# A change to a kernel

A Trainium2 kernel in Tile for eight cores. Each change is traced through the code before it is run; then its result is given, and at the end why.

## The inputs

From the reference program:

~~~python
D_MODEL = 1024
BATCH = 1
SEQ = 1024
DEPTH = 1
GRID_W = 64
CTX_LEN = 256
N_MIXERS = 2
A_HEADS = 4
A_DK = 128
A_DV = 256
N_DIR = 2
CHUNK = 64
D_FF = 2816
EPS = 1e-6
A_PROJ = 2 * A_HEADS * A_DK + A_HEADS * A_DV + D_MODEL + 2 * N_DIR * A_HEADS
N_A = sum(1 for i in range(DEPTH) if i % N_MIXERS == 0)
N_B = DEPTH - N_A
kernel_name = "hybrid_mlstm_shortconv_convglu_prefix_dit"
_drawn_inputs = setup_float32
def setup_float32(seed: int = 0) -> dict:
    key = jax.random.key(0)
    ks = jax.random.split(key, 24)
    nrm = lambda k, s, sc: jax.random.normal(k, s, jnp.float32) * sc
    D = D_MODEL
    b_i = nrm(ks[10], (N_A, N_DIR, A_HEADS), 0.1)
    b_f = jnp.linspace(3.0, 6.0, A_HEADS, dtype=jnp.float32) + nrm(ks[11], (N_A, N_DIR, A_HEADS), 0.1)
    a_b_gate = jnp.stack([b_i, b_f], axis=1).reshape(N_A, 2 * N_DIR * A_HEADS)
    return {
        "x": nrm(ks[0], (BATCH, SEQ, D), 1.0),
        "c": nrm(ks[1], (BATCH, D), 1.0),
        "ctx": nrm(ks[2], (BATCH, CTX_LEN, D), 1.0),
        "c_ctx": nrm(ks[3], (D,), 1.0),
        "w_mod": nrm(ks[4], (DEPTH, D, 6 * D), 0.5 * D ** -0.5),
        "b_mod": nrm(ks[5], (DEPTH, 6 * D), 0.02),
        "g_mix": 1.0 + nrm(ks[6], (DEPTH, D), 0.05),
        "g_ffn": 1.0 + nrm(ks[7], (DEPTH, D), 0.05),
        "a_w_in": nrm(ks[8], (N_A, D, A_PROJ), D ** -0.5),
        "a_b_gate": a_b_gate,
        "a_head_gain": 1.0 + nrm(ks[9], (N_A, A_HEADS * A_DV), 0.05),
        "a_w_out": nrm(ks[12], (N_A, A_HEADS * A_DV, D), (A_HEADS * A_DV) ** -0.5),
        "b_w_in": nrm(ks[13], (N_B, D, 3 * D), D ** -0.5),
        "b_w_conv": nrm(ks[14], (N_B, 3, D), 3 ** -0.5),
        "b_w_out": nrm(ks[15], (N_B, D, D), D ** -0.5),
        "f_w_up": nrm(ks[16], (DEPTH, D, 2 * D_FF), D ** -0.5),
        "f_w_conv": nrm(ks[17], (DEPTH, 3, D_FF), 3 ** -0.5),
        "f_b_conv": nrm(ks[18], (DEPTH, D_FF), 0.02),
        "f_w_down": nrm(ks[19], (DEPTH, D_FF, D), D_FF ** -0.5),
        "g_final": 1.0 + nrm(ks[20], (D,), 0.05),
    }
def setup_float32(seed=0):
    import zlib
    import numpy as np
    out = dict(_drawn_inputs(seed))
    spreads = {}
    factors = {'g_ffn': 3.643, 'a_head_gain': 6.609, 'f_b_conv': 8.0}
    for name, (base, spread) in spreads.items():
        noise = np.random.default_rng([zlib.crc32(name.encode()), seed]).standard_normal(out[name].shape)
        drawn = base * np.exp(spread * noise) if base else spread * noise
        out[name] = __import__('jax').numpy.asarray(drawn.astype(out[name].dtype))
    for name, factor in factors.items():
        out[name] = (out[name] * factor).astype(out[name].dtype)
    return out
def setup_inputs():
    return {k: jnp.asarray(v).astype(jnp.bfloat16) for k, v in setup_float32(0).items()}
~~~

## The kernel

This version passes the check below. Parts that the changes do not touch are left out, as marked.

~~~python
import numpy as np
import concourse.bass as bass
from concourse import mybir
from concourse.replica_groups import get_cc_xor_peer_info
BF = mybir.dt.bfloat16
F32 = mybir.dt.float32
ALU = mybir.AluOpType
ACT = mybir.ActivationFunctionType
AX = mybir.AxisListType
P = 128
D = 1024
KD = 8
DFF = 2816
NF = 22
EPS = 1e-6
GROUPS = [list(range(8))]
BIG = 1.0e30
def input_shard_spec():
    return {}
def kernel(tc, ins, outs):
    nc = tc.nc
    out = outs[0]
    pid = nc.partition_id()
# ... lines 24 to 30 left out
    w_out = ins["a_w_out"][0]
# ... lines 32 to 52 left out
    with ExitStack() as es:
# ... lines 54 to 57 left out
        es1 = ExitStack()
# ... lines 59 to 61 left out
        def psb(shape, dt=F32):
            return pp.tile(shape, dt, name="ps", tag="ps")
        def pss(shape, dt=F32):
            return pg.tile(shape, dt, name="pss", tag="pss")
        ET = mybir.EngineType
        order_a = tc.manual_schedule(engines={ET.PE, ET.DVE, ET.Activation, ET.SP})
        order_a.__enter__()
        crow = e1.tile([16, P], BF, name="crow")
# ... lines 70 to 72 left out
        wm1 = e1.tile([P, KD, 256], BF, name="wm1")
        nc.sync.dma_start(out=wm1[:], in_=w_mod[:, bass.ds(pid * 256, 256)].rearrange("(k p) c -> p k c", p=P))
        identb = cp.tile([P, P], BF, name="identb")
        nc.scalar.dma_start(out=identb[:], in_=eye_d[:])
        xl = e1.tile([P, 4, D], BF, name="xl")
        for c in range(4):
            nc.sync.dma_start(out=xl[:, c, :], in_=x[bass.ds(half * 512 + c * P, P), :])
        xc = e1.tile([P, 2, D], BF, name="xc")
        onesf = cp.tile([P, P], F32, name="onesf")
        nc.vector.memset(onesf[:], 1.0)
        nones = cp.tile([4, P], F32, name="nones")
        nc.vector.memset(nones[:], -1.0)
        onesb = cp.tile([P, P], BF, name="onesb")
        nc.vector.memset(onesb[:], 1.0)
        zf = cp.tile([P, 8], F32, name="zf")
        nc.vector.memset(zf[:], 0.0)
        lf = ep.tile([P, 2, 8], F32, name="lf")
        nc.vector.memset(lf[:], 0.0)
        off = ep.tile([P, 2, 8], F32, name="off")
        nc.vector.memset(off[:], 0.0)
        epst = cp.tile([P, 2], F32, name="epst")
        nc.vector.memset(epst[:, 0:1], D * EPS)
        nc.vector.memset(epst[:, 1:2], EPS)
        negbig = cp.tile([2, 512], F32, name="negbig")
        nc.vector.memset(negbig[:], -BIG)
        vrow2 = ep.tile([56, P], BF, name="vrow2")
        nc.scalar.dma_start(out=vrow2[0:48, :], in_=b_mod[0].rearrange("(j p) -> j p", p=P))
        nc.scalar.dma_start(out=vrow2[48:56, :], in_=ins["g_mix"][0].rearrange("(f p) -> f p", p=P))
        ctab = cp.tile([P, 4], F32, name="ctab")
        nc.gpsimd.dma_start(out=ctab[:], in_=tab_d[bass.ds(pid, 1), :].broadcast_to([P, 4]))
        bgt = ep.tile([P, 16], BF, name="bgt")
        nc.gpsimd.dma_start(out=bgt[:], in_=ins["a_b_gate"][0:1, :].broadcast_to([P, 16]))
        selt = cp.tile([2, 2, P], F32, name="selt")
        nc.gpsimd.dma_start(out=selt[:].rearrange("p a b -> p (a b)"), in_=sel_d[:])
        identf_t = cp.tile([P, P], F32, name="identf_t")
        nc.vector.tensor_copy(out=identf_t[:], in_=identb[:])
        identf = identf_t[:]
        def warm(t, n, w=512):
            for _ in range(n):
                nc.tensor.matmul(t[:, 0:w], lhsT=identb[:], rhs=wm1[:, 0:2, :].rearrange("p a b -> p (a b)")[:, 0:w], start=True, stop=True)
        cth = e1.tile([16, P], F32, name="cth")
# ... lines 114 to 116 left out
        csl = e1.tile([16, P], BF, name="csl")
# ... lines 118 to 120 left out
        scT = ep.tile([P, 2, KD], BF, name="scT")
# ... lines 122 to 126 left out
        m1c = e1.tile([P, 2, 2], F32, name="m1c")
# ... lines 128 to 130 left out
        m1 = e1.tile([4, P], F32, name="m1")
        nc.vector.tensor_copy(out=m1[:], in_=psr[:])
        m1all = e1.tile([4, 8, P], F32, name="m1all")
        with tc.collective(replica_groups=GROUPS, shared_outs=[m1all[:]], sems=1, stream="m1") as cc:
            (recv,) = cc.sems
            inc = cc.remote_dma_broadcast_einops(m1all[:], m1[:], remote_sem=recv, repeat="R p f -> S p R f")
            cc.wait_inc(recv, inc, acquire=[m1all[:]])
        wg = ep.tile([P, KD, 16], BF, name="wg")
        nc.vector.tensor_copy(out=xc[0:1, 0, 0:1], in_=m1[0:1, 0:1])
# ... lines 140 to 142 left out
        wkv = ep.tile([P, KD, 384], BF, name="wkv")
        nc.sync.dma_start(out=wkv[:, :, 0:128], in_=w_in[:, bass.ds(head * 128 + 512, 128)].rearrange("(k p) c -> p k c", p=P))
        nc.sync.dma_start(out=wkv[:, :, 128:384], in_=w_in[:, bass.ds(head * 256 + 1024, 256)].rearrange("(k p) c -> p k c", p=P))
        cstf = cp.tile([P, 4, P], F32, name="cstf")
        nc.sync.dma_start(out=cstf[:].rearrange("p a b -> p (a b)"), in_=cst_d[:])
        wq = ep.tile([P, KD, 128], BF, name="wq")
        nc.sync.dma_start(out=wq[:], in_=w_in[:, bass.ds(head * 128, 128)].rearrange("(k p) c -> p k c", p=P))
        wm2 = ep.tile([P, KD, 512], BF, name="wm2")
        nc.sync.dma_start(out=wm2[:], in_=w_mod[:, bass.ds(pid * 512 + 2048, 512)].rearrange("(k p) c -> p k c", p=P))
        wo = ep.tile([P, KD, 256], BF, name="wo")
        nc.sync.dma_start(out=wo[:], in_=w_in[:, bass.ds(head * 256 + 2048, 256)].rearrange("(k p) c -> p k c", p=P))
        gainB = ep.tile([P, 256], BF, name="gainB")
        nc.sync.dma_start(out=gainB[:], in_=ins["a_head_gain"][0:1, bass.ds(head * 256, 256)].broadcast_to([P, 256]))
        wout = wp.tile([P, KD, D], BF, name="wout")
        nc.sync.dma_start(out=wout[:, 0:4, :], in_=w_out[0:512, :].rearrange("(k p) c -> p k c", p=P))
        vrow = ep.tile([104, P], BF, name="vrow")
# ... lines 159 to 162 left out
        xo = ep.tile([P, D], BF, name="xo")
# ... lines 164 to 166 left out
        GRP = [(0, 4), (4, 8), (8, 12), (12, 16), (16, 20), (20, 22)]
        wup, wupg, wupv = [], [], []
        for gi, (a, b) in enumerate(GRP):
            wu = wp.tile([P, 2 * KD, (b - a) * P], BF, name=f"wu{gi}")
            wup.append(wu)
            wupg.append(wu[:, 0:KD, :])
            wupv.append(wu[:, KD:2 * KD, :])
        def load_up(gi):
            a, b = GRP[gi]
            nc.sync.dma_start(out=wupg[gi], in_=w_up[:, a * P:b * P].rearrange("(k p) c -> p k c", p=P))
            nc.sync.dma_start(out=wupv[gi], in_=w_up[:, DFF + a * P:DFF + b * P].rearrange("(k p) c -> p k c", p=P))
        ss = e1.tile([P, 6], F32, name="ss")
        junk = e1.tile([P, D], BF, name="junk")
        junk2 = e1.tile([P, D], BF, name="junk2")
        junk3 = e1.tile([P, D], BF, name="junk3")
        rs = e1.tile([P, 6], F32, name="rs")
        xn = e1.tile([P, 6, D], BF, name="xn")
        src = [xl[:, 0, :], xl[:, 1, :], xl[:, 2, :], xl[:, 3, :], xc[:, 0, :], xc[:, 1, :]]
        def sq_act(i):
            nc.scalar.activation(junk[:], src[i], ACT.Square, accum_out=ss[:, i:i + 1])
        def sq_dve(i):
            nc.vector.scalar_tensor_tensor(junk2[:], src[i], 1.0, src[i], ALU.mult, ALU.mult, accum_out=ss[:, i:i + 1])
        def rstd(a, b):
            nc.scalar.activation(rs[:, a:b], ss[:, a:b], ACT.Ln, bias=epst[:, 0:1])
            nc.scalar.activation(rs[:, a:b], rs[:, a:b], ACT.Exp, scale=-0.5)
        def norm(i):
            nc.vector.tensor_scalar(xn[:, i, :], src[i], rs[:, i:i + 1], 32.0, ALU.mult, ALU.mult)
        hxT = ep.tile([P, KD, 768], BF, name="hxT")
        psv2 = pss([P, 56], BF)
        nc.tensor.transpose(psv2[:], vrow2[:], identb[0:56, 0:56])
        vec2 = cp.tile([P, 56], F32, name="vec2")
        nc.vector.tensor_copy(out=vec2[:], in_=psv2[:])
        jk = pss([P, 512])
        warm(jk, 4)
        pts = [psb([P, 2, 512], BF) for _ in range(4)]
        ptc = [psb([P, 4, 256], BF) for _ in range(2)]
        def tr(c):
            for k in range(KD):
                if c < 4:
                    nc.tensor.transpose(pts[k // 2][:, k % 2, c * P:(c + 1) * P], xn[:, c, k * P:(k + 1) * P], identb[:])
                else:
                    nc.tensor.transpose(ptc[k // 4][:, k % 4, (c - 4) * P:(c - 3) * P], xn[:, c, k * P:(k + 1) * P], identb[:])
        sq_act(0)
        rstd(0, 1)
        sq_dve(1)
        norm(0)
        tr(0)
        warm(jk, 1)
        sq_act(2)
        rstd(1, 3)
        sq_dve(3)
        norm(1)
        norm(2)
        tr(1)
        warm(jk, 1)
        tr(2)
        sq_act(4)
        rstd(3, 5)
        norm(3)
        norm(4)
        tr(3)
        sq_act(5)
        rstd(5, 6)
        ps = pss([P, 8, 2, 2])
        for r in range(8):
            nc.tensor.transpose(ps[:, r, :, :].rearrange("p i j -> p (i j)"), m1all[:, r, :], identf[0:4, 0:4])
        mod1 = cp.tile([P, 16, 2], F32, name="mod1")
        nc.vector.tensor_tensor(mod1[:].rearrange("p (r j) i -> p r j i", j=2), ps[:].rearrange("p r i j -> p r j i"), vec2[:, 0:16].rearrange("p (r j) -> p r j", j=2).unsqueeze(3).to_broadcast([P, 8, 2, 2]), ALU.add)
        A1 = cp.tile([P, 2, KD], F32, name="A1")
        for i in range(2):
            nc.vector.scalar_tensor_tensor(A1[:, i, :], mod1[:, 8:16, i], 1.0, vec2[:, 48:56], ALU.add, ALU.mult)
        bgh = ep.tile([P, 4], BF, name="bgh")
        nc.vector.tensor_copy(out=bgh[:], in_=bgt[:].rearrange("p (j h) -> p j h", h=4)[:, :, bass.ds(head, 1)].rearrange("p j h -> p (j h)"))
        norm(5)
        jk3 = pss([P, 512])
        tr(4)
        tr(5)
        warm(jk3, 3)
        def ev_act(o, i, k, v):
            nc.scalar.activation(o, i, ACT.Identity, bias=mod1[:, k, v:v + 1], scale=A1[:, v, k:k + 1])
        def ev_dve(o, i, k, v):
            nc.vector.tensor_scalar(o, i, A1[:, v, k:k + 1], mod1[:, k, v:v + 1], ALU.mult, ALU.add)
        for k in range(KD):
            (ev_act if k // 2 in (0, 2) else ev_dve)(hxT[:, k, 0:512], pts[k // 2][:, k % 2, :], k, 0)
        for k in range(KD):
            (ev_act if k < 4 else ev_dve)(hxT[:, k, 512:768], ptc[k // 4][:, k % 4, :], k, 1)
        es2.close()
        e2 = es1.enter_context(tc.sbuf_pool(name="e2", bufs=1, reuse_waits="tile"))
        e3 = es1.enter_context(tc.sbuf_pool(name="e3", bufs=2, reuse_waits="tile"))
        Ks = ep.tile([P, 6, P], BF, name="Ks")
        Vs = ep.tile([P, 6, 257], BF, name="Vs")
        nc.gpsimd.memset(Vs[:, :, 256:257], 1.0)
        maskm = e2.tile([P, 2, P], BF, name="maskm")
        nc.gpsimd.tensor_copy(out=maskm[:], in_=cstf[:, 2:4, :])
        pks = {}
        def kv(i, ks=range(KD)):
            if i not in pks:
                pks[i] = psb([P, 384])
            for k in ks:
                nc.tensor.matmul(pks[i][:], lhsT=hxT[:, k, i * P:(i + 1) * P], rhs=wkv[:, k, :], start=(k == 0), stop=(k == KD - 1))
        def kv_out(i):
            nc.scalar.activation(Ks[:, i, :], pks[i][:, 0:128], ACT.Copy, scale=128.0 ** -0.5)
            nc.scalar.activation(Vs[:, i, 0:256], pks[i][:, 128:384], ACT.Copy)
        pgt = pss([P, 6, 16])
        def gates(tiles, ks):
            for q, k in enumerate(ks):
                for i in tiles:
                    nc.tensor.matmul(pgt[:, i, :], lhsT=hxT[:, k, i * P:(i + 1) * P], rhs=wg[:, k, :], start=(i == 0 and q == 0), stop=(q == KD - 1), skip_group_check=True)
        gates(range(4), (0, 2, 1, 3, 6, 4, 7, 5))
        kv(0)
        gates(range(4, 6), (4, 0, 5, 1, 6, 2, 7, 3))
        kv(1)
        gt = ep.tile([P, 6, 4], F32, name="gt")
        nc.vector.tensor_tensor(gt[:].unsqueeze(3), pgt[:].rearrange("p i (j h) -> p i j h", h=4)[:, :, :, bass.ds(head, 1)], bgh[:].unsqueeze(1).unsqueeze(3).to_broadcast([P, 6, 4, 1]), ALU.add)
        af = ep.tile([P, 6, 2], F32, name="af")
        nc.vector.scalar_tensor_tensor(af[:], gt[:, :, 2:4], -1.0, gt[:, :, 2:4], ALU.mult, ALU.max)
# ... lines 283 to 298 left out
        av = ep.tile([P, 2, 6], F32, name="av")
# ... lines 300 to 302 left out
        am = ep.tile([P, 4], F32, name="am")
        nc.vector.tensor_reduce(am[:, 0:2], av[:, :, 0:4], AX.X, ALU.max)
        nc.vector.tensor_reduce(am[:, 2:4], av[:, :, 4:6], AX.X, ALU.max)
        on_f, on_b = ctab[:, 0:1], ctab[:, 1:2]
        tmpc = ep.tile([P, 4], F32, name="tmpc")
        asel = ep.tile([P, 4], F32, name="asel")
        RG = ep.tile([P, 2, 2], F32, name="RG")
        nc.vector.tensor_copy(out=RG[:, 0, 1:2], in_=pb[:, 0, 4:5])
        nc.vector.tensor_copy(out=RG[:, 1, 1:2], in_=pb[:, 1, 0:1])
        gctx = ep.tile([P, 2], F32, name="gctx")
        nc.vector.tensor_copy(out=gctx[:], in_=pb[:, :, 7])
        nc.vector.tensor_scalar(tmpc[:], av[:, 0, 0:4], on_b, None, ALU.mult)
        nc.vector.scalar_tensor_tensor(asel[:], av[:, 1, 0:4], on_f, tmpc[:], ALU.mult, ALU.add)
        kv_out(1)
        pam = pss([4, P])
        nc.tensor.transpose(pam[:], am[:], identf)
        par = psb([2, 512])
        for c in range(4):
            nc.tensor.transpose(par[:, c * P:(c + 1) * P], av[:, :, c], identf)
        mx = ep.tile([4, 1], F32, name="mx")
        nc.vector.tensor_reduce(mx[:], pam[:], AX.X, ALU.max)
        dg = ep.tile([4, 4], F32, name="dg")
        nc.vector.tensor_scalar(dg[:], identf[0:4, 0:4], mx[:], None, ALU.mult)
        arow = e2.tile([2, 512], F32, name="arow")
        nc.vector.tensor_copy(out=arow[:], in_=par[:])
        pmx = pss([P, 4])
        nc.tensor.matmul(pmx[:], lhsT=nones[:], rhs=dg[:], start=True, stop=True)
        kv(2, range(4, 8))
        kv(3)
        kv_out(2)
        nc.vector.tensor_copy(out=RG[:, :, 0], in_=pmx[:, 0:2])
        sumr = ep.tile([P, 2], F32, name="sumr")
        tm2 = ep.tile([P, 2], F32, name="tm2")
        nc.vector.tensor_scalar(tm2[:], RG[:, 0, :], on_b, None, ALU.mult)
        nc.vector.scalar_tensor_tensor(sumr[:], RG[:, 1, :], on_f, tm2[:], ALU.mult, ALU.add)
        nR4 = ep.tile([P, 2], F32, name="nR4")
        nc.vector.tensor_scalar(nR4[:], pmx[:, 2:4], 0.0, None, ALU.min)
        sall = ep.tile([1, 8, 2], F32, name="sall")
        with tc.collective(replica_groups=GROUPS, shared_outs=[sall[:]], sems=1, stream="sc") as cc:
            (recv,) = cc.sems
            inc = cc.remote_dma_broadcast_einops(sall[:], sumr[0:1, :], remote_sem=recv, repeat="R p f -> S p R f")
            cc.wait_inc(recv, inc, acquire=[sall[:]])
        wst = ep.tile([P, 4], F32, name="wst")
        nc.scalar.activation(wst[:], asel[:], ACT.Exp, bias=sumr[:, 0:1])
        kv_out(3)
        wcx = ep.tile([P, 2, 2], F32, name="wcx")
        for d in range(2):
            nc.scalar.activation(wcx[:, d, :], av[:, d, 4:6], ACT.Exp, bias=nR4[:, d:d + 1])
        pq = psb([P, 512])
        for k in range(KD):
            nc.tensor.matmul(pq[:], lhsT=wq[:, k, :], rhs=hxT[:, k, 0:512], start=(k == 0), stop=(k == KD - 1))
        Kw = e2.tile([P, 4, P], BF, name="Kw")
        MX = e2.tile([2, 2, 512], F32, name="MX")
        for c in range(4):
            nc.vector.tensor_scalar(Kw[:, c, :], Ks[:, c, :], wst[:, c:c + 1], None, ALU.mult)
        nc.vector.tensor_tensor_scan(MX[:, 1, ::-1], arow[:, ::-1], negbig[:], -BIG, ALU.max, ALU.max)
        pkt = psb([P, 512], BF)
        for c in range(4):
            nc.tensor.transpose(pkt[:, c * P:(c + 1) * P], Ks[:, c, :], identb[:])
        pst = psb([P, 257])
        for c in range(4):
            nc.tensor.matmul(pst[:], lhsT=Kw[:, c, :], rhs=Vs[:, c, :], start=(c == 0), stop=(c == 3))
        QT = e2.tile([P, 512], BF, name="QT")
        nc.scalar.activation(QT[:], pq[:], ACT.Copy)
        Cown = e2.tile([P, 260], BF, name="Cown")
        nc.gpsimd.memset(Cown[:, 257:260], 0.0)
        nc.scalar.activation(Cown[:, 0:257], pst[:], ACT.Copy)
        Cpar = e2.tile([P, 257], BF, name="Cpar")
        with tc.collective(replica_groups=GROUPS, shared_outs=[Cpar[:]], sems=1, stream="st") as cc:
            (recv,) = cc.sems
            for arm in tc.SwitchCoreId([mybir.EngineType.Pool], n=128):
                peer = get_cc_xor_peer_info(arm.logical, 1, node_id_4=arm.node_id_4)
                cc.remote_dma(Cpar[:], Cown[:, 0:257], remote_sem=recv, pid=peer.peer_pid, routing_id=peer.peer_routing_id, dma_engine_mask=peer.peer_dma_mask)
                cc.wait_inc(recv, peer.peer_dma_mask.bit_count(), acquire=[Cpar[:]])
        nc.scalar.activation(wout[0:1, 4:5, 0:1], Cown[0:1, 0:1].unsqueeze(1), ACT.Copy)
        nc.sync.dma_start(out=wout[:, 4:8, :], in_=w_out[512:1024, :].rearrange("(k p) c -> p k c", p=P))
        load_up(0)
        load_up(1)
        Et = e2.tile([P, 2, 2560], BF, name="Et")
        def W(d, c):
            return Et[:, d, c * 512:(c + 1) * 512]
        Ein = e2.tile([P, 2, 512], BF, name="Ein")
        Qin = e2.tile([P, 2, 512], BF, name="Qin")
        pMs = {}
        def decay(d):
            for c in range(4):
                lo, hi = (c * P, 512) if d == 0 else (0, (c + 1) * P)
                nc.scalar.activation(W(d, c)[:, lo:hi], pMs[d][:, lo:hi], ACT.Exp, bias=av[:, d, c:c + 1])
        def mask(d):
            dv = Et[:, d, :].rearrange("p (c t) -> p c t", t=640)[:, :, 0:P]
            nc.vector.tensor_tensor(dv, dv, maskm[:, d, :].unsqueeze(1).to_broadcast([P, 4, P]), ALU.min)
        def bmax(d):
            pMs[d] = pss([P, 512])
            nc.tensor.matmul(pMs[d][:], lhsT=selt[:, d, :], rhs=MX[:, d, :], start=True, stop=True)
        KT = e2.tile([P, 512], BF, name="KT")
        nc.scalar.activation(KT[:], pkt[:], ACT.Copy)
        bmax(1)
        kv(4)
        nc.vector.tensor_tensor_scan(MX[:, 0, :], arow[:], negbig[:], -BIG, ALU.max, ALU.max)
        decay(1)
        partner = head * 2 + 1 - half
        sp_ = ep.tile([1, 2], F32, name="sp_")
        bcum = ep.tile([P, 2, 4], F32, name="bcum")
        nc.vector.tensor_tensor(bcum[:].rearrange("p d i -> p i d"), gt[:, 0:4, 0:2], av[:, :, 0:4].rearrange("p d i -> p i d"), ALU.subtract)
        Rce = ep.tile([P, 2], F32, name="Rce")
        nc.vector.tensor_sub(Rce[:], gctx[:], nR4[:])
        nc.vector.tensor_copy(out=sp_[:], in_=sall[:, bass.ds(partner, 1), :].rearrange("p a b -> p (a b)"))
        bmax(0)
        kv(5, range(4))
        psp = psb([P, 2])
        nc.tensor.matmul(psp[:, 0:1], lhsT=nones[0:1, :], rhs=sp_[:, 0:1], start=True, stop=True)
        nc.tensor.matmul(psp[:, 1:2], lhsT=onesf[0:1, :], rhs=sp_[:, 1:2], start=True, stop=True)
        kv(5, range(4, 8))
        po0 = psb([P, 2, 256])
        pSs = [psb([P, 512]) for _ in range(4)]
        po1 = psb([P, 2, 256])
        pos = [po0, po1]
        for c in range(4):
            nc.tensor.matmul(pSs[c][:], lhsT=KT[:, c * P:(c + 1) * P], rhs=QT[:], start=True, stop=True)
        def oproj(q):
            for c in range(2):
                for k in range(KD):
                    nc.tensor.matmul(pos[q][:, c, :], lhsT=hxT[:, k, (q * 2 + c) * P:(q * 2 + c + 1) * P], rhs=wo[:, k, :], start=(k == 0), stop=(k == KD - 1))
        oproj(0)
        oproj(1)
        sg = e2.tile([P, 4, 256], F32, name="sg")
        def sig(q):
            s_ = sg[:, 2 * q:2 * q + 2, :]
            nc.scalar.activation(s_, pos[q][:], ACT.Exp, scale=-1.0)
            nc.scalar.activation(s_, s_, ACT.Ln, bias=1.0)
            nc.scalar.activation(s_, s_, ACT.Exp, scale=-1.0)
            nc.gpsimd.tensor_tensor(s_, s_, gainB[:].unsqueeze(1).to_broadcast([P, 2, 256]), ALU.mult)
        def score(d, c):
            lo, hi = (c * P, 512) if d == 0 else (0, (c + 1) * P)
            nc.vector.scalar_tensor_tensor(W(d, c)[:, lo:hi], W(d, c)[:, lo:hi], es_[:, d, c:c + 1], pSs[c][:, lo:hi], ALU.min, ALU.mult)
        RP = ep.tile([P, 2], F32, name="RP")
        gP = ep.tile([P, 2], F32, name="gP")
        nc.vector.scalar_tensor_tensor(RP[:], ctab[:, 0:2], psp[:, 0:1], ctab[:, 2:4], ALU.mult, ALU.add)
        nc.vector.tensor_scalar(gP[:], ctab[:, 0:2], psp[:, 1:2], None, ALU.mult)
        Rm = ep.tile([P, 2], F32, name="Rm")
        nc.vector.tensor_max(Rm[:], Rce[:], RP[:])
        nR = ep.tile([P, 2], F32, name="nR")
        nc.vector.scalar_tensor_tensor(nR[:], Rm[:], -1.0, gP[:], ALU.mult, ALU.subtract)
        es_ = ep.tile([P, 2, 4], F32, name="es_")
        for d in (1, 0):
            nc.scalar.activation(es_[:, d, :], av[:, d, 0:4], ACT.Exp, bias=nR[:, d:d + 1])
        Rin = ep.tile([P, 2], F32, name="Rin")
        nc.vector.tensor_add(Rin[:], Rm[:], gP[:])
        cw = ep.tile([P, 2, 2], F32, name="cw")
        nc.vector.tensor_sub(cw[:, 0, :], Rce[:], Rm[:])
        nc.vector.tensor_sub(cw[:, 1, :], RP[:], Rm[:])
        kv_out(4)
        decay(0)
        kv_out(5)
        for d in range(2):
            nc.scalar.activation(Ein[:, d, :], pMs[d][:], ACT.Exp, bias=Rin[:, d:d + 1])
        nc.scalar.activation(cw[:], cw[:], ACT.Exp)
        sig(0)
        mask(1)
        score(1, 0)
        Kcw = e2.tile([P, 2, 2, P], BF, name="Kcw")
        def kcw(c2):
            for d in range(2):
                nc.vector.tensor_scalar(Kcw[:, d, c2, :], Ks[:, 4 + c2, :], wcx[:, d, c2:c2 + 1], None, ALU.mult)
        score(1, 1)
        score(1, 2)
        score(1, 3)
        kcw(0)
        mask(0)
        score(0, 0)
        kcw(1)
        for d in range(2):
            nc.vector.tensor_scalar(Ein[:, d, :], Ein[:, d, :], 1.0, None, ALU.min)
            nc.gpsimd.tensor_tensor(Qin[:, d, :], Ein[:, d, :], QT[:], ALU.mult)
        score(0, 1)
        Cctx = e2.tile([P, 2, 257], F32, name="Cctx")
        pcx = [psb([P, 257]) for _ in range(2)]
        for d in range(2):
            for c in range(2):
                nc.tensor.matmul(pcx[d][:], lhsT=Kcw[:, d, c, :], rhs=Vs[:, 4 + c, :], start=(c == 0), stop=(c == 1))
            nc.scalar.activation(Cctx[:, d, :], pcx[d][:], ACT.Copy, scale=cw[:, 0, d:d + 1])
        sig(1)
        psm2 = pss([P, 4])
        for j in range(4):
            for k in range(KD):
                nc.tensor.matmul(psm2[:, j:j + 1], lhsT=wm2[:, k, j * P:(j + 1) * P], rhs=scT[:, 0, k:k + 1], start=(k == 0), stop=(k == KD - 1))
        m2c = ep.tile([P, 4], F32, name="m2c")
        nc.vector.tensor_copy(out=m2c[:], in_=psm2[:])
        psr2 = pss([4, P])
        nc.tensor.transpose(psr2[:], m2c[:], identf)
        m2 = ep.tile([4, P], F32, name="m2")
        nc.vector.tensor_copy(out=m2[:], in_=psr2[:])
        m2all = ep.tile([4, 8, P], F32, name="m2all")
        with tc.collective(replica_groups=GROUPS, shared_outs=[m2all[:]], sems=1, stream="m2") as cc:
            (recv,) = cc.sems
            inc = cc.remote_dma_broadcast_einops(m2all[:], m2[:], remote_sem=recv, repeat="R p f -> S p R f")
            cc.wait_inc(recv, inc, acquire=[m2all[:]])
        Cin = e2.tile([P, 2, 257], BF, name="Cin")
        for d in range(2):
            nc.vector.scalar_tensor_tensor(Cin[:, d, :], Cpar[:], cw[:, 1, d:d + 1], Cctx[:, d, :], ALU.mult, ALU.add)
        pfl = pss([P, 2, 4, 2])
        for d in range(2):
            for c in range(4):
                nc.tensor.transpose(pfl[:, d, c, :], MX[:, d, c * P:(c + 1) * P], identf[0:2, 0:2])
        flo = ep.tile([P, 2, 4], F32, name="flo")
# ... lines 508 to 511 left out
        den = ep.tile([P, 4, 2], F32, name="den")
        hs = ep.tile([P, 4], F32, name="hs")
        yp = e2.tile([P, 4, 256], BF, name="yp")
        yall = e2.tile([64, 8, 256], BF, name="yall")
        pns, pds, hhs, hts = {}, {}, {}, {}
        def pv(j):
            pds[j] = pss([P, 2])
            pns[j] = psb([P, 2, 256])
            for d in range(2):
                ws = [(W(d, c)[:, j * P:(j + 1) * P], Vs[:, c, :]) for c in (range(0, j + 1) if d == 0 else range(j, 4))]
                ws.append((Qin[:, d, j * P:(j + 1) * P], Cin[:, d, :]))
                for q, (w_, v_) in enumerate(ws):
                    nc.tensor.matmul(pds[j][:, d:d + 1], lhsT=w_, rhs=v_[:, 256:257], start=(q == 0), stop=(q == len(ws) - 1))
            for d in range(2):
                ws = [(W(d, c)[:, j * P:(j + 1) * P], Vs[:, c, :]) for c in (range(0, j + 1) if d == 0 else range(j, 4))]
                ws.append((Qin[:, d, j * P:(j + 1) * P], Cin[:, d, :]))
                for q, (w_, v_) in enumerate(ws):
                    nc.tensor.matmul(pns[j][:, d, :], lhsT=w_, rhs=v_[:, 0:256], start=(q == 0), stop=(q == len(ws) - 1))
        def r_den(j):
            nc.vector.tensor_tensor(den[:, j, :], pds[j][:], flo[:, :, j], ALU.max)
            nc.vector.scalar_tensor_tensor(den[:, j, :], pds[j][:], -1.0, den[:, j, :], ALU.mult, ALU.max)
            nc.vector.reciprocal(den[:, j, :], den[:, j, :])
            hts[j] = e3.tile([P, 256], F32, name="ht")
            nc.scalar.activation(hts[j][:], pns[j][:, 0, :], ACT.Copy, scale=den[:, j, 0:1])
        def r_h(j):
            hhs[j] = e3.tile([P, 256], F32, name="hh")
            nc.vector.scalar_tensor_tensor(hhs[j][:], pns[j][:, 1, :], den[:, j, 1:2], hts[j][:], ALU.mult, ALU.add)
            nc.scalar.activation(hts[j][:], hhs[j][:], ACT.Square, accum_out=hs[:, j:j + 1])
            nc.scalar.activation(hs[:, j:j + 1], hs[:, j:j + 1], ACT.Ln, scale=1.0 / 256, bias=epst[:, 1:2])
            nc.scalar.activation(hs[:, j:j + 1], hs[:, j:j + 1], ACT.Exp, scale=-0.5)
        def r_y(j):
            nc.vector.scalar_tensor_tensor(yp[:, j, :], hhs[j][:], hs[:, j:j + 1], sg[:, j, :], ALU.mult, ALU.mult)
        pv(0)
        score(0, 2)
        pv(1)
        r_den(0)
        score(0, 3)
        pv(2)
        r_den(1)
        r_h(0)
        pv(3)
        r_den(2)
        r_h(1)
        r_y(0)
        r_den(3)
        r_h(2)
        r_y(1)
        r_h(3)
        r_y(2)
        r_y(3)
        pxo = psb([P, KD, P], BF)
        for k in range(KD):
            nc.tensor.transpose(pxo[:, k, :], xo[:, k * P:(k + 1) * P], identb[:])
        psv = pss([P, 104], BF)
        nc.tensor.transpose(psv[:], vrow[:], identb[0:104, 0:104])
        pm2 = pss([P, 32])
        for r in range(8):
            nc.tensor.transpose(pm2[:, r * 4:(r + 1) * 4], m2all[:, r, :], identf[0:4, 0:4])
        jk2 = psb([P, 512])
        for _ in range(12):
            nc.tensor.matmul(jk2[:], lhsT=identb[:], rhs=QT[:], start=True, stop=True)
        with tc.collective(replica_groups=GROUPS, shared_outs=[yall[:]], sems=1, stream="y") as cc:
            (recv,) = cc.sems
            tot = 0
            for rho in range(8):
                j, r = rho // 2, rho % 2
                tot += cc.remote_dma_broadcast_einops(yall[rho * 8:(rho + 1) * 8, :, :], yp[r * 64:(r + 1) * 64, j, :], remote_sem=recv, rearrange="R (S w) c -> S w R c")
            cc.wait_inc(recv, tot, acquire=[yall[:]])
        vec = cp.tile([P, 104], F32, name="vec")
        mod2 = cp.tile([P, 32], F32, name="mod2")
        A2 = cp.tile([P, KD], F32, name="A2")
        gf = cp.tile([P, KD], F32, name="gf")
        xoT = cp.tile([P, KD, P], BF, name="xoT")
# ... lines 585 to 593 left out
        ypT = cp.tile([P, KD, P], BF, name="ypT")
        for hp in range(2):
# ... lines 596 to 603 left out
            else:
                nc.scalar.activation(ypT[:, 4:8, :], pyt[:], ACT.Copy)
        order_a.__exit__(None, None, None)
        es1.close()
        fp = es.enter_context(tc.sbuf_pool(name="fp", bufs=1, reuse_waits="tile"))
        fw = es.enter_context(tc.sbuf_pool(name="fw", bufs=2, reuse_waits="tile"))
        wdn = fp.tile([P, NF, D], BF, name="wdn")
        for a in range(0, NF, 4):
            b = min(NF, a + 4)
            nc.sync.dma_start(out=wdn[:, a:b, :], in_=w_dn[a * P:b * P, :].rearrange("(k p) c -> p k c", p=P))
        order_b = tc.manual_schedule(engines={ET.PE, ET.DVE, ET.Activation})
        order_b.__enter__()
        x1 = fp.tile([P, KD, P], F32, name="x1")
        xa = fp.tile([P, KD, P], BF, name="xa")
        sq = fp.tile([P, KD, P], BF, name="sq")
        pss2 = psb([P, P])
        for n in range(KD):
            py = psb([P, P])
            for kc in range(KD):
                nc.tensor.matmul(py[:], lhsT=wout[:, kc, n * P:(n + 1) * P], rhs=ypT[:, kc, :], start=(kc == 0), stop=(kc == KD - 1))
            nc.vector.scalar_tensor_tensor(x1[:, n, :], py[:], mod2[:, n:n + 1], xoT[:, n, :], ALU.mult, ALU.add)
            nc.scalar.activation(sq[:, n, :], x1[:, n, :], ACT.Square)
            nc.vector.tensor_scalar(xa[:, n, :], x1[:, n, :], A2[:, n:n + 1], None, ALU.mult)
            if n:
                nc.tensor.matmul(pss2[:], lhsT=onesb[:], rhs=sq[:, n - 1, :], start=(n == 1), stop=False)
        nc.tensor.matmul(pss2[:], lhsT=onesb[:], rhs=sq[:, KD - 1, :], start=False, stop=True)
        rst = fp.tile([P, P], F32, name="rst")
        rstb = fp.tile([P, P], BF, name="rstb")
        nc.scalar.activation(rst[:], pss2[:], ACT.Ln, bias=epst[:, 0:1])
        nc.scalar.activation(rstb[:], rst[:], ACT.Exp, scale=-0.5)
        h2 = fp.tile([P, KD, P], BF, name="h2")
        for n in range(0, KD, 2):
            t = fw.tile([P, 2, P], BF, name="h2t")
            nc.vector.tensor_tensor(t[:], xa[:, n:n + 2, :], rstb[:].unsqueeze(1).to_broadcast([P, 2, P]), ALU.mult)
            nc.vector.tensor_scalar(h2[:, n, :], t[:, 0, :], mod2[:, 8 + n:9 + n], None, ALU.add)
            nc.scalar.activation(h2[:, n + 1, :], t[:, 1, :], ACT.Identity, bias=mod2[:, 9 + n:10 + n])
        u = fp.tile([P, NF, P], BF, name="u")
        for gi, (a, b) in enumerate(GRP):
            nj = b - a
            pgate = psb([P, 4, P])
            pval = psb([P, 4, P])
            def up(pt_, w_, jj, k):
                first = k == 0 and (jj == 0 or gi)
                nc.tensor.matmul(pt_[:, jj, :], lhsT=w_[:, k, jj * P:(jj + 1) * P], rhs=h2[:, k, :], start=bool(first), stop=(k == KD - 1), skip_group_check=(gi == 0))
            if gi == 0:
                for k in range(KD):
                    for jj in range(nj):
                        up(pgate, wupg[gi], jj, k)
                    for jj in range(nj):
                        up(pval, wupv[gi], jj, k)
            else:
                for jj in range(nj):
                    for k in range(KD):
                        up(pgate, wupg[gi], jj, k)
                for jj in range(nj):
                    for k in range(KD):
                        up(pval, wupv[gi], jj, k)
            cv = fw.tile([P, 4, P], F32, name="cv")
            for jj in range(nj):
                f = a + jj
                nc.scalar.activation(cv[:, jj, :], pgate[:, jj, :], ACT.Identity, bias=vec[:, 66 + f:67 + f], scale=vec[:, 22 + f:23 + f])
            for jj in range(nj):
                f = a + jj
                nc.vector.scalar_tensor_tensor(cv[:, jj, 8:128], pgate[:, jj, 0:120], vec[:, f:f + 1], cv[:, jj, 8:128], ALU.mult, ALU.add)
                nc.vector.scalar_tensor_tensor(cv[:, jj, 0:120], pgate[:, jj, 8:128], vec[:, 44 + f:45 + f], cv[:, jj, 0:120], ALU.mult, ALU.add)
            sl = fw.tile([P, 4, P], BF, name="sl")
            nc.scalar.activation(sl[:, 0:nj, :], cv[:, 0:nj, :], ACT.Silu)
            nc.vector.tensor_tensor(u[:, a:b, :], pval[:, 0:nj, :], sl[:, 0:nj, :], ALU.mult)
        nc.scalar.preload_act_table_set("natural_log_exp_and_others")
        x2 = x1
        sq2 = fp.tile([P, KD, P], BF, name="sq2")
        oT = fp.tile([P, KD, P], BF, name="oT")
        ov = out[0].rearrange("(h r k w) d -> h r w k d", h=2, r=8, k=8)
        NB = 12
        pfs = [psb([P, 2, P]) for _ in range(4)]
        for ns in (range(0, 4), range(4, 8)):
            for f in range(NB):
                for n in ns:
                    nc.tensor.matmul(pfs[n // 2][:, n % 2, :], lhsT=wdn[:, f, n * P:(n + 1) * P], rhs=u[:, f, :], start=(f == 0 and n % 2 == 0), stop=False, skip_group_check=True)
        prows = [pss([64, 1]) for _ in range(2)]
        pots = [psb([64, D], BF) for _ in range(2)]
        def dn_mm(hf, n):
            ts = slice(hf * 64, (hf + 1) * 64)
            pf = pfs[n // 2]
            for f in range(NB, NF):
                nc.tensor.matmul(pf[:, n % 2, ts], lhsT=wdn[:, f, n * P:(n + 1) * P], rhs=u[:, f, ts], start=False, stop=(f == NF - 1), skip_group_check=True)
        def dn_ev(hf, n):
            ts = slice(hf * 64, (hf + 1) * 64)
            pf = pfs[n // 2]
            nc.vector.scalar_tensor_tensor(x2[:, n, ts], pf[:, n % 2, ts], mod2[:, 24 + n:25 + n], x1[:, n, ts], ALU.mult, ALU.add)
            nc.scalar.activation(sq2[:, n, ts], x2[:, n, ts], ACT.Square)
            nc.vector.tensor_scalar(oT[:, n, ts], x2[:, n, ts], gf[:, n:n + 1], None, ALU.mult)
        def dn_tr(hf, n):
            ts = slice(hf * 64, (hf + 1) * 64)
            nc.tensor.transpose(pots[hf][:, n * P:(n + 1) * P], oT[:, n, ts], identb[:])
            nc.tensor.matmul(prows[hf][:], lhsT=sq2[:, n, ts], rhs=onesb[:, 0:1], start=(n == 0), stop=(n == KD - 1))
        def dn_out(hf):
            prow, pot = prows[hf], pots[hf]
            rst3 = fp.tile([64, 1], F32, name=f"rst3{hf}")
# ... lines 703 to 707 left out
            with tc.collective(replica_groups=GROUPS, shared_outs=[oall[:, 1:8, :]], sems=1, stream=f"o{hf}") as cc:
                (recv,) = cc.sems
                for arm in tc.SwitchCoreId([mybir.EngineType.Pool], n=128):
# ... lines 711 to 714 left out
                    else:
                        cc.wait_entry_barrier(synchronizes=[])
                        tot = sum(get_cc_xor_peer_info(arm.logical + k, k, node_id_4=arm.node_id_4).peer_dma_mask.bit_count() for k in range(1, 8))
                        cc.wait_inc(recv, tot, acquire=[oall[:, 1:8, :]])
            for r in range(8):
                nc.sync.dma_start(out=ov[hf, r], in_=oall[r * 8:(r + 1) * 8, :, :])
        LAG = 4
# ... lines 722 to 737 left out
~~~

## The check

Each version is built for the chip and then run in the instruction-level simulator with its race detector on. The run must end, and the outputs must be finite and agree with the reference within bounds. A version can fail by a data race, a semaphore race, a deadlock, NaN or inf, wrong values, a read of memory that it has not written, or a refusal by the build. The simulator fills memory that was never written with NaN and refuses most reads of bytes that still belong to an earlier tile. Tile gives a tile its slot at its first write; tiles of one tag take their slots in the order in which the code first writes them, while other ready work may be reordered; a deadlock over slots is found when the kernel is built.

## Change 1, to the kernel above

~~~diff
--- before.py
+++ after.py
@@ -214,22 +214,20 @@
         warm(jk, 1)
         sq_act(2)
         rstd(1, 3)
-        sq_dve(3)
         norm(1)
         norm(2)
         tr(1)
-        warm(jk, 1)
-        tr(2)
-        sq_act(4)
-        rstd(3, 5)
-        norm(3)
-        norm(4)
-        tr(3)
-        sq_act(5)
-        rstd(5, 6)
+        sq_act(3)
+        rstd(3, 4)
+        sq_dve(4)
         ps = pss([P, 8, 2, 2])
         for r in range(8):
             nc.tensor.transpose(ps[:, r, :, :].rearrange("p i j -> p (i j)"), m1all[:, r, :], identf[0:4, 0:4])
+        tr(2)
+        norm(3)
+        tr(3)
+        sq_act(5)
+        rstd(4, 6)
         mod1 = cp.tile([P, 16, 2], F32, name="mod1")
         nc.vector.tensor_tensor(mod1[:].rearrange("p (r j) i -> p r j i", j=2), ps[:].rearrange("p r i j -> p r j i"), vec2[:, 0:16].rearrange("p (r j) -> p r j", j=2).unsqueeze(3).to_broadcast([P, 8, 2, 2]), ALU.add)
         A1 = cp.tile([P, 2, KD], F32, name="A1")
@@ -237,6 +235,7 @@
             nc.vector.scalar_tensor_tensor(A1[:, i, :], mod1[:, 8:16, i], 1.0, vec2[:, 48:56], ALU.add, ALU.mult)
         bgh = ep.tile([P, 4], BF, name="bgh")
         nc.vector.tensor_copy(out=bgh[:], in_=bgt[:].rearrange("p (j h) -> p j h", h=4)[:, :, bass.ds(head, 1)].rearrange("p j h -> p (j h)"))
+        norm(4)
         norm(5)
         jk3 = pss([P, 512])
         tr(4)
@@ -252,7 +251,7 @@
             (ev_act if k < 4 else ev_dve)(hxT[:, k, 512:768], ptc[k // 4][:, k % 4, :], k, 1)
         es2.close()
         e2 = es1.enter_context(tc.sbuf_pool(name="e2", bufs=1, reuse_waits="tile"))
-        e3 = es1.enter_context(tc.sbuf_pool(name="e3", bufs=2, reuse_waits="tile"))
+        e3 = es1.enter_context(tc.sbuf_pool(name="e3", bufs=3, reuse_waits="tile"))
         Ks = ep.tile([P, 6, P], BF, name="Ks")
         Vs = ep.tile([P, 6, 257], BF, name="Vs")
         nc.gpsimd.memset(Vs[:, :, 256:257], 1.0)
@@ -323,13 +322,10 @@
         nc.vector.tensor_reduce(mx[:], pam[:], AX.X, ALU.max)
         dg = ep.tile([4, 4], F32, name="dg")
         nc.vector.tensor_scalar(dg[:], identf[0:4, 0:4], mx[:], None, ALU.mult)
-        arow = e2.tile([2, 512], F32, name="arow")
-        nc.vector.tensor_copy(out=arow[:], in_=par[:])
         pmx = pss([P, 4])
         nc.tensor.matmul(pmx[:], lhsT=nones[:], rhs=dg[:], start=True, stop=True)
         kv(2, range(4, 8))
         kv(3)
-        kv_out(2)
         nc.vector.tensor_copy(out=RG[:, :, 0], in_=pmx[:, 0:2])
         sumr = ep.tile([P, 2], F32, name="sumr")
         tm2 = ep.tile([P, 2], F32, name="tm2")
@@ -344,40 +340,31 @@
             cc.wait_inc(recv, inc, acquire=[sall[:]])
         wst = ep.tile([P, 4], F32, name="wst")
         nc.scalar.activation(wst[:], asel[:], ACT.Exp, bias=sumr[:, 0:1])
+        nc.vector.tensor_copy(out=wout[0:1, 4:5, 0:1], in_=sumr[0:1, 0:1].unsqueeze(1))
+        nc.sync.dma_start(out=wout[:, 4:8, :], in_=w_out[512:1024, :].rearrange("(k p) c -> p k c", p=P))
+        arow = e2.tile([2, 512], F32, name="arow")
+        nc.vector.tensor_copy(out=arow[:], in_=par[:])
+        kv_out(2)
         kv_out(3)
         wcx = ep.tile([P, 2, 2], F32, name="wcx")
         for d in range(2):
             nc.scalar.activation(wcx[:, d, :], av[:, d, 4:6], ACT.Exp, bias=nR4[:, d:d + 1])
         pq = psb([P, 512])
+        pkt = psb([P, 512], BF)
         for k in range(KD):
             nc.tensor.matmul(pq[:], lhsT=wq[:, k, :], rhs=hxT[:, k, 0:512], start=(k == 0), stop=(k == KD - 1))
+        for c in range(4):
+            nc.tensor.transpose(pkt[:, c * P:(c + 1) * P], Ks[:, c, :], identb[:])
         Kw = e2.tile([P, 4, P], BF, name="Kw")
         MX = e2.tile([2, 2, 512], F32, name="MX")
+        nc.vector.tensor_tensor_scan(MX[:, 1, ::-1], arow[:, ::-1], negbig[:], -BIG, ALU.max, ALU.max)
         for c in range(4):
             nc.vector.tensor_scalar(Kw[:, c, :], Ks[:, c, :], wst[:, c:c + 1], None, ALU.mult)
-        nc.vector.tensor_tensor_scan(MX[:, 1, ::-1], arow[:, ::-1], negbig[:], -BIG, ALU.max, ALU.max)
-        pkt = psb([P, 512], BF)
-        for c in range(4):
-            nc.tensor.transpose(pkt[:, c * P:(c + 1) * P], Ks[:, c, :], identb[:])
         pst = psb([P, 257])
-        for c in range(4):
-            nc.tensor.matmul(pst[:], lhsT=Kw[:, c, :], rhs=Vs[:, c, :], start=(c == 0), stop=(c == 3))
         QT = e2.tile([P, 512], BF, name="QT")
         nc.scalar.activation(QT[:], pq[:], ACT.Copy)
-        Cown = e2.tile([P, 260], BF, name="Cown")
-        nc.gpsimd.memset(Cown[:, 257:260], 0.0)
-        nc.scalar.activation(Cown[:, 0:257], pst[:], ACT.Copy)
-        Cpar = e2.tile([P, 257], BF, name="Cpar")
-        with tc.collective(replica_groups=GROUPS, shared_outs=[Cpar[:]], sems=1, stream="st") as cc:
-            (recv,) = cc.sems
-            for arm in tc.SwitchCoreId([mybir.EngineType.Pool], n=128):
-                peer = get_cc_xor_peer_info(arm.logical, 1, node_id_4=arm.node_id_4)
-                cc.remote_dma(Cpar[:], Cown[:, 0:257], remote_sem=recv, pid=peer.peer_pid, routing_id=peer.peer_routing_id, dma_engine_mask=peer.peer_dma_mask)
-                cc.wait_inc(recv, peer.peer_dma_mask.bit_count(), acquire=[Cpar[:]])
-        nc.scalar.activation(wout[0:1, 4:5, 0:1], Cown[0:1, 0:1].unsqueeze(1), ACT.Copy)
-        nc.sync.dma_start(out=wout[:, 4:8, :], in_=w_out[512:1024, :].rearrange("(k p) c -> p k c", p=P))
-        load_up(0)
-        load_up(1)
+        KT = e2.tile([P, 512], BF, name="KT")
+        nc.scalar.activation(KT[:], pkt[:], ACT.Copy)
         Et = e2.tile([P, 2, 2560], BF, name="Et")
         def W(d, c):
             return Et[:, d, c * 512:(c + 1) * 512]
@@ -394,12 +381,12 @@
         def bmax(d):
             pMs[d] = pss([P, 512])
             nc.tensor.matmul(pMs[d][:], lhsT=selt[:, d, :], rhs=MX[:, d, :], start=True, stop=True)
-        KT = e2.tile([P, 512], BF, name="KT")
-        nc.scalar.activation(KT[:], pkt[:], ACT.Copy)
         bmax(1)
-        kv(4)
         nc.vector.tensor_tensor_scan(MX[:, 0, :], arow[:], negbig[:], -BIG, ALU.max, ALU.max)
-        decay(1)
+        for c in range(4):
+            nc.tensor.matmul(pst[:], lhsT=Kw[:, c, :], rhs=Vs[:, c, :], start=(c == 0), stop=(c == 3))
+        Cown = e2.tile([P, 260], BF, name="Cown")
+        nc.gpsimd.memset(Cown[:, 257:260], 0.0)
         partner = head * 2 + 1 - half
         sp_ = ep.tile([1, 2], F32, name="sp_")
         bcum = ep.tile([P, 2, 4], F32, name="bcum")
@@ -407,18 +394,30 @@
         Rce = ep.tile([P, 2], F32, name="Rce")
         nc.vector.tensor_sub(Rce[:], gctx[:], nR4[:])
         nc.vector.tensor_copy(out=sp_[:], in_=sall[:, bass.ds(partner, 1), :].rearrange("p a b -> p (a b)"))
-        bmax(0)
-        kv(5, range(4))
         psp = psb([P, 2])
         nc.tensor.matmul(psp[:, 0:1], lhsT=nones[0:1, :], rhs=sp_[:, 0:1], start=True, stop=True)
         nc.tensor.matmul(psp[:, 1:2], lhsT=onesf[0:1, :], rhs=sp_[:, 1:2], start=True, stop=True)
-        kv(5, range(4, 8))
+        pSs = [psb([P, 512]) for _ in range(4)]
+        for c in range(4):
+            nc.tensor.matmul(pSs[c][:], lhsT=KT[:, c * P:(c + 1) * P], rhs=QT[:], start=True, stop=True)
+        decay(1)
+        nc.scalar.activation(Cown[:, 0:257], pst[:], ACT.Copy)
+        Cpar = e2.tile([P, 257], BF, name="Cpar")
+        with tc.collective(replica_groups=GROUPS, shared_outs=[Cpar[:]], sems=1, stream="st") as cc:
+            (recv,) = cc.sems
+            for arm in tc.SwitchCoreId([mybir.EngineType.Pool], n=128):
+                peer = get_cc_xor_peer_info(arm.logical, 1, node_id_4=arm.node_id_4)
+                cc.remote_dma(Cpar[:], Cown[:, 0:257], remote_sem=recv, pid=peer.peer_pid, routing_id=peer.peer_routing_id, dma_engine_mask=peer.peer_dma_mask)
+                cc.wait_inc(recv, peer.peer_dma_mask.bit_count(), acquire=[Cpar[:]])
+        nc.scalar.activation(wupg[0][0:1, 0:1, 0:1], Cown[0:1, 0:1].unsqueeze(1), ACT.Copy)
+        load_up(0)
+        load_up(1)
+        bmax(0)
+        kv(4)
+        kv(5)
         po0 = psb([P, 2, 256])
-        pSs = [psb([P, 512]) for _ in range(4)]
         po1 = psb([P, 2, 256])
         pos = [po0, po1]
-        for c in range(4):
-            nc.tensor.matmul(pSs[c][:], lhsT=KT[:, c * P:(c + 1) * P], rhs=QT[:], start=True, stop=True)
         def oproj(q):
             for c in range(2):
                 for k in range(KD):
@@ -460,21 +459,23 @@
         sig(0)
         mask(1)
         score(1, 0)
+        score(1, 1)
         Kcw = e2.tile([P, 2, 2, P], BF, name="Kcw")
         def kcw(c2):
             for d in range(2):
                 nc.vector.tensor_scalar(Kcw[:, d, c2, :], Ks[:, 4 + c2, :], wcx[:, d, c2:c2 + 1], None, ALU.mult)
-        score(1, 1)
         score(1, 2)
         score(1, 3)
         kcw(0)
         mask(0)
         score(0, 0)
+        score(0, 1)
         kcw(1)
+        score(0, 2)
+        score(0, 3)
         for d in range(2):
             nc.vector.tensor_scalar(Ein[:, d, :], Ein[:, d, :], 1.0, None, ALU.min)
             nc.gpsimd.tensor_tensor(Qin[:, d, :], Ein[:, d, :], QT[:], ALU.mult)
-        score(0, 1)
         Cctx = e2.tile([P, 2, 257], F32, name="Cctx")
         pcx = [psb([P, 257]) for _ in range(2)]
         for d in range(2):
@@ -542,10 +543,8 @@
         def r_y(j):
             nc.vector.scalar_tensor_tensor(yp[:, j, :], hhs[j][:], hs[:, j:j + 1], sg[:, j, :], ALU.mult, ALU.mult)
         pv(0)
-        score(0, 2)
         pv(1)
         r_den(0)
-        score(0, 3)
         pv(2)
         r_den(1)
         r_h(0)
@@ -555,8 +554,8 @@
         r_y(0)
         r_den(3)
         r_h(2)
+        r_h(3)
         r_y(1)
-        r_h(3)
         r_y(2)
         r_y(3)
         pxo = psb([P, KD, P], BF)
@@ -624,9 +623,13 @@
             nc.vector.scalar_tensor_tensor(x1[:, n, :], py[:], mod2[:, n:n + 1], xoT[:, n, :], ALU.mult, ALU.add)
             nc.scalar.activation(sq[:, n, :], x1[:, n, :], ACT.Square)
             nc.vector.tensor_scalar(xa[:, n, :], x1[:, n, :], A2[:, n:n + 1], None, ALU.mult)
-            if n:
-                nc.tensor.matmul(pss2[:], lhsT=onesb[:], rhs=sq[:, n - 1, :], start=(n == 1), stop=False)
-        nc.tensor.matmul(pss2[:], lhsT=onesb[:], rhs=sq[:, KD - 1, :], start=False, stop=True)
+            if n > 1:
+                nc.tensor.matmul(pss2[:], lhsT=onesb[:], rhs=sq[:, n - 2, :], start=(n == 2), stop=False)
+        for n in (KD - 2, KD - 1):
+            nc.tensor.matmul(pss2[:], lhsT=onesb[:], rhs=sq[:, n, :], start=False, stop=(n == KD - 1))
+        jk4 = pss([P, 512])
+        for _ in range(5):
+            nc.tensor.matmul(jk4[:], lhsT=identb[:], rhs=wout[:, 0, 0:512], start=True, stop=True)
         rst = fp.tile([P, P], F32, name="rst")
         rstb = fp.tile([P, P], BF, name="rstb")
         nc.scalar.activation(rst[:], pss2[:], ACT.Ln, bias=epst[:, 0:1])
@@ -665,6 +668,8 @@
             for jj in range(nj):
                 f = a + jj
                 nc.vector.scalar_tensor_tensor(cv[:, jj, 8:128], pgate[:, jj, 0:120], vec[:, f:f + 1], cv[:, jj, 8:128], ALU.mult, ALU.add)
+            for jj in range(nj):
+                f = a + jj
                 nc.vector.scalar_tensor_tensor(cv[:, jj, 0:120], pgate[:, jj, 8:128], vec[:, 44 + f:45 + f], cv[:, jj, 0:120], ALU.mult, ALU.add)
             sl = fw.tile([P, 4, P], BF, name="sl")
             nc.scalar.activation(sl[:, 0:nj, :], cv[:, 0:nj, :], ACT.Silu)
~~~

### Trace

1. Hunks in order.
   - Norm prologue: tile 3's sum of squares moves to ACT and tile 4's to DVE. The rstd ranges become (3,4) and (4,6). The eight `ps` transposes go ahead of `tr(2)`, one `warm(jk, 1)` goes, and `norm(4)` moves after `bgh`.
   - `e3` goes from bufs 2 to 3 (tags ht, hh).
   - `arow` and `kv_out(2)` move after `wst`. The `wout[:, 4:8]` load moves up behind a DVE touch from `sumr`.
   - `pkt`, `KT`, `pst`, `Cown`, the `st` collective, `pSs`, `decay(1)`, `bmax(0)`, `kv(4)` and `kv(5)` are reordered (tags ps and pss). An ACT touch of `wupg[0]` now precedes `load_up(0)`.
   - All scores come before `pv`. `r_h(3)` precedes `r_y(1)`.
   - `pss2` sums with lag 2, and a new `jk4` (tag pss) is added.
   - The two `cv` updates are split into two loops.

2. Does every `rs` column have its sum first? ACT runs sq 0, rstd(0,1), sq 2, rstd(1,3), sq 3, rstd(3,4), sq 5, rstd(4,6). DVE runs sq 1, norms 0, 1, 2, sq 4, norm 3, mod1, A1, bgh, norms 4, 5. Columns 1 and 4 of `ss` come from `sq_dve`, columns 0, 2, 3, 5 from `sq_act`: all six. `rstd(4, 6)` waits on `sq_dve(4)`, which needs only `src[4]` = `xc[:, 0, :]`. The load of `xc` lies in omitted lines; its consumer merely changes engine, and Tile tracks the read. `norm(4)` and `norm(5)` precede `tr(4)` and `tr(5)`. Each `xn` row is written before its transposes.

3. Does putting `ps` ahead of `tr(2)` block PE? The transposes wait for `m1all`, whose producer `m1` precedes on DVE, and nothing in that collective needs `tr(2)`. With two pss slots, `psv2` is freed by the `vec2` copy and `ps` takes its place. `jk` ends at the warm after `tr(0)`, so `jk3` has that slot, and `pgt` follows `ps` after `mod1`. No DVE instruction ahead of `mod1` waits on a later transpose.

4. Slots of tag ps. `pts` and `ptc` are six full banks live at once, so at least six slots exist; two pss beside them make eight. Near the move the order of first writes is pks2, par, pks3, pq, pkt, pst, psp, pSs0..3, pks4, pks5, po0, po1, pcx0, pcx1. (Part of `kv(2)` is in omitted lines.)
   - pq, pkt: beside pks2, par, pks3 the count is five.
   - pst: sixth, written after `bmax(1)`.
   - psp needs a release: par by the `arow` copy, or pks2 by `kv_out(2)`. Both depend on earlier PE work only.
   - pSs0..3 need pks and pq/pkt freed. ACT performs `kv_out(2)`, `kv_out(3)`, wcx, QT, KT ahead of `decay(1)`. pst, psp and four pSs make exactly six.

5. At six, can `kv(4)` start? It and `kv(5)` take the slots of pst and psp; pst's is free after `nc.scalar.activation(Cown[:, 0:257], pst[:], ACT.Copy)`. On ACT that follows `decay(1)`, which needs `pMs[1]` from `bmax(1)`, earlier on PE. psp's slot is freed by `RP` and `gP` on DVE. Ahead of those DVE has only scan 0, bcum, Rce and the `sp_` copy from `sall`; none waits for `kv(5)`. Closed.

6. Then po0 needs pks4, freed by `kv_out(4)`, and po1 needs pks5, freed by `kv_out(5)`. On ACT these follow the `es_` exponentials (from psp through `nR`) and `decay(0)` (from `bmax(0)`, ahead of `kv(4)` on PE). `sig(0)`, the first ACT work to need `oproj(0)`, comes after `kv_out(5)`. No cycle.

7. pcx0 and pcx1 find pSs0..3, po0 and po1 live. `sig(1)`, which frees po1, sits after the Cctx copies on ACT, so a suspicion arises: can pcx1 starve? po0 goes at the first Exp of `sig(0)`. pSs0 goes at `score(0, 0)`, and the others by `score(0, 3)`; these precede or accompany `kcw(1)` on DVE and need no pcx. Two slots are therefore available. The pns tiles later meet free pSs slots.

8. Two pss slots: pam and pmx die on DVE (`mx`, and `RG`/`nR4`), then pMs1 and pMs0 hold both until the Ein exponentials, which need nothing from psm2. psm2 then follows. pds2 waits for `r_den(0)`, dependent only on `pv(0)`.

9. PE order after `pq`: the pkt transposes read `Ks[:, 0..3]`, written by `kv_out` on ACT from earlier matmuls. `bmax(1)` reads the reverse scan of `arow`. pst reads `Kw`, which waits for `wst`, and pSs reads KT and QT. DVE order is sumr, wout touch, arow, scan 1, Kw, scan 0, so each input comes earlier in its queue.

10. The touches. `wout[0:1, 4:5, 0:1]` gets an fp32-to-bf16 DVE copy from a [1,1,1] view, both operands in SBUF. The following DMA overwrites all of `wout[:, 4:8, :]`, and Tile orders that overlap. The ACT touch writes `wupg[0][0:1, 0:1, 0:1]`, and `load_up(0)` covers both halves of wu0. No touched element survives. Columns 257:260 of `Cown` are not sent.

11. Does the collective `st` keep its order? `Cown` is complete before `remote_dma`, `acquire=[Cpar[:]]` remains, and `sc` still precedes `st` on every core. `sp_` precedes the sending of Cown only through PE's psp and pSs work; `sall` needs only each core's `sumr`, so no core waits on a peer's `st` first.

12. Scores: `mask(1)` precedes the d=1 scores and `mask(0)` the d=0 ones; `decay(0)` is ahead on ACT. Each (d, c) still occurs once: (1,0..3), (0,0..3). `kcw(0)` and `kcw(1)` follow `kv_out(4)` and `kv_out(5)`. `Ein` and `Qin` merely come later, before `pv`.

13. `e3`: after `r_y(0)` frees hh0, hh1, hh2 and hh3 fill three slots before `r_y(1)`. ht3 reuses ht0 or a free slot; ht0's last use is the Square in `r_h(0)`. Two slots would have left hh3 waiting on a later DVE instruction; `bufs=3` closes that. The growth is 2 KiB per partition.

14. `pss2`: n=2 starts with sq[0], n=7 adds sq[5], then 6 and 7 with stop on 7. Eight terms, one start, own bank. `jk4` multiplies `identb` by loaded `wout[:, 0, 0:512]`, 512 fp32 columns: the Trainium skill puts that at exactly one PSUM bank. It is never read, and is free before `prows`.

15. `cv`: each jj gets its 8:128 update before its 0:120 update, both on DVE, with the same operands, so the sum is unchanged.

16. Weighing: no fault emerged. The riskiest new access is the first write of pks4 and pks5 with pst, psp and pSs filling six banks; the `Cown` copy and the `gP` line, both ahead in queues that do not need `kv(4)` or `kv(5)`, close it. The forecast is a pass, with remaining doubt over the omitted lines.

Verdict before the run: it passes the check (chance of passing: 87 in 100).

### Result

The version passed the check.

## Why change 1 passed

A near version deadlocked:

~~~text
concourse.bass_interp.DeadlockException: Deadlock detected!
Tile hh_1153 (needed by I-1154, InstTensorScalarPtr from kernel.py::539) is waiting for a slot of tag 'hh' (without tag= or offset=, a tile's tag is its name) of pool 'e3' (bufs=2); all of that tag's slots are held by hh_1137, hh_1148.
If the tiles on a line above must be live at the same time, raise bufs= for their tag or give some of them another tag.
Core 0, ins I-1155, InstActivation from kernel.py::540 deadlocked waiting for instruction I-1154, InstTensorScalarPtr from kernel.py::539 to complete in instruction I-1155
[cut]
~~~

From that version to this one:

~~~diff
--- before.py
+++ after.py
@@ -252,5 +252,5 @@
         es2.close()
         e2 = es1.enter_context(tc.sbuf_pool(name="e2", bufs=1, reuse_waits="tile"))
-        e3 = es1.enter_context(tc.sbuf_pool(name="e3", bufs=2, reuse_waits="tile"))
+        e3 = es1.enter_context(tc.sbuf_pool(name="e3", bufs=3, reuse_waits="tile"))
         Ks = ep.tile([P, 6, P], BF, name="Ks")
         Vs = ep.tile([P, 6, 257], BF, name="Vs")
~~~

The easiest place to break is the moved `r_h(3)`, now ahead of `r_y(1)`. Each `r_h(j)` writes a new `hh` tile, and only `r_y(j)` reads it last, through `hhs[j][:]`. After `r_y(0)` the DVE writes hh2 in `r_h(2)` and hh3 in `r_h(3)`, while hh1 still waits for `r_y(1)`: three tiles live at once. The order of DVE work is fixed by `tc.manual_schedule(engines={ET.PE, ET.DVE, ET.Activation, ET.SP})`, so `r_y(1)` cannot come forward to release hh1.

`e3 = es1.enter_context(tc.sbuf_pool(name="e3", bufs=3, reuse_waits="tile"))` holds them. The near version differs only in `bufs=2`. Its message says `hh_1153`, needed by I-1154, waits for a slot of tag 'hh' held by `hh_1137` and `hh_1148`; these are likely hh3, hh1 and hh2. I-1155, likely the Square in `r_h(3)`, then waits for I-1154.

The deciding rule, that a tag's slots must cover the tiles live together, comes from the message; the live set comes from the code. In the kernel before the change `r_y(1)` stood before `r_h(3)`, so two slots sufficed.

On a chip. No chip run of this version is shown, and a pass in the simulator leaves that open.

The trace in hindsight. The forecast was right. Step 13 decided it: three `hh` tiles live, "`bufs=3` closes that", as the near run shows.

False details, none changing the outcome:
- Step 6, "these follow ... `decay(0)`": the code has `kv_out(4)`, then `decay(0)`, then `kv_out(5)`, so only the last follows.
- Step 7, "these precede or accompany `kcw(1)`": `score(0, 2)` and `score(0, 3)` follow it; pSs0 and pSs1 are freed before.
- Step 8, "dependent only on `pv(0)`": `r_den(0)` also reads `flo[:, :, j]`, written in left-out lines.
- Step 11, "`sp_` precedes the sending of Cown": the pst matmuls and `bmax(1)` stand before psp on PE, so the send does not need `sp_`.

Step 16 ranked pks4 and pks5 above `hh`. Steps 2 and 4 rested partly on left-out lines.

To carry over. When a change moves the writer of a rotating tile ahead of the last reader of an earlier tile of the same tag under a fixed engine order, count the tiles live at that writer and compare them with the pool's `bufs`.
